# A change to a kernel

A Trainium2 kernel in Tile. Each change is traced through the code before it is run; then its result is given, and at the end why.

## The inputs

From the reference program:

~~~python
D_MODEL = 1024
BATCH = 1
SEQ = 4096
DEPTH = 1
D_PLE = 256
D_MIX = D_MODEL
D_CONV = D_MIX // 2
D_SGU = D_MIX - D_CONV
CONV_GROUPS = 8
CONV_WIDTH = 31
N_SGU_HEADS = 8
SGU_HEAD_DIM = D_SGU // N_SGU_HEADS
CHUNK = 128
LN_EPS = 1e-5
ALPHA = (2 * DEPTH) ** 0.25
BETA = (8 * DEPTH) ** -0.25
D_IN = 3 * D_CONV + 3 * D_SGU
kernel_name = "hybrid_conformer_conv_chunked_sgu_deepnorm"
_first_inputs = setup_inputs
_narrow_inputs = setup_inputs
~~~

The reference program's inputs, by name, type and shape:

~~~text
x: float32 [1, 4096, 1024]
p: float32 [1, 1, 4096, 256]
ln_emb_g: float32 [1024]
ln_emb_b: float32 [1024]
w_in: float32 [1, 1024, 3072]
conv_w: float32 [1, 31, 512]
conv_b: float32 [1, 512]
conv_ln_g: float32 [1, 512]
conv_ln_b: float32 [1, 512]
sgu_ln_g: float32 [1, 512]
sgu_ln_b: float32 [1, 512]
w_s: float32 [1, 8, 128, 128]
b_s: float32 [1, 8, 128]
w_out: float32 [1, 1024, 1024]
post_ln_g: float32 [1, 1024]
post_ln_b: float32 [1, 1024]
w_ple: float32 [1, 256, 1024]
w_ple_gate: float32 [1, 1024, 1024]
b_ple_gate: float32 [1, 1024]
~~~

## The kernel

This version passes the check below.

~~~python
from contextlib import ExitStack
import concourse.bass as bass
import concourse.tile as tile
from concourse import mybir
from concourse.masks import make_identity
from concourse._compat import with_exitstack
F32 = mybir.dt.float32
F32R = mybir.dt.float32r
AF = mybir.ActivationFunctionType
ALU = mybir.AluOpType
ADD, SUB, MUL = ALU.add, ALU.subtract, ALU.mult
PSUM = bass.MemoryType.PSUM
DRAM = bass.MemoryType.DRAM
P = 128
S = 4096
D = 1024
KT = D // P
TB = 512
NB = S // TB
C = 512
CT = C // P
W31 = 31
NE = 16
SB = 1024
NS = S // SB
HALO = NE - 1
NH = 8
HD = C // NH
NP = S // (2 * P)
EPS = 1e-5
ALPHA = 2.0 ** 0.25
ORDER = (1, 5, 6, 3, 7, 2, 4)
ROW = {1: 0, 2: 1, 3: 2, 4: 3, 5: 4, 6: 5, 7: 6}
class Background:
    def __init__(self):
        self.items = []
    def add(self, gen):
        self.items.append(gen)
    def step(self, n):
        while n > 0 and self.items:
            try:
                next(self.items[0])
                n -= 1
            except StopIteration:
                self.items.pop(0)
    def drain(self):
        while self.items:
            self.step(1)
@with_exitstack
def hybrid_layer_kernel(
    ctx: ExitStack,
    tc: tile.TileContext,
    x: bass.AP,
    pT: bass.AP,
    wq: bass.AP,
    wp: bass.AP,
    ws: bass.AP,
    cw: bass.AP,
    cb: bass.AP,
    erow: bass.AP,
    srow: bass.AP,
    crow: bass.AP,
    prow: bass.AP,
    grow: bass.AP,
    bsv: bass.AP,
    out: bass.AP,
):
    nc = tc.nc
    dma = nc.sync.dma_start
    act = nc.scalar.activation
    tt = nc.vector.tensor_tensor
    ptt = nc.gpsimd.tensor_tensor
    stt = nc.vector.scalar_tensor_tensor
    ID = AF.Identity
    const = ctx.enter_context(tc.tile_pool(name="const", bufs=1))
    dram = ctx.enter_context(tc.tile_pool(name="dram", bufs=1, space=DRAM))
    pool = ctx.enter_context(tc.tile_pool(name="pool", bufs=1))
    psum = ctx.enter_context(tc.tile_pool(name="psum", bufs=1, space=PSUM))
    def wtile(name):
        return pool.tile([P, 4, C], F32R, tag="w", name=name, bufs=14)
    def big(shape, name, dt=F32):
        return pool.tile(shape, dt, tag="big", name=name, bufs=7)
    def atile(name):
        return pool.tile([P, 4, P], F32R, tag="a", name=name, bufs=14)
    def utile(shape, name, dt=F32):
        return pool.tile(shape, dt, tag="u", name=name, bufs=7)
    def pbank(tag, name, bufs=1):
        return psum.tile([P, C], F32, tag=tag, name=name, bufs=bufs)
    def sbank(name):
        return pbank("S", name, 2)
    def quad(t):
        return t.rearrange("p (k x) -> p k x", k=4)
    def flat(t):
        return t.rearrange("p k x -> p (k x)")
    ident = const.tile([P, P], F32, name="ident")
    make_identity(nc, ident)
    nhalf = const.tile([P, 2], F32, name="nhalf")
    nc.gpsimd.memset(nhalf, -0.5)
    cw_sb = const.tile([P, CT, W31], F32, name="cw_sb")
    cs_sb = const.tile([P, CT, NE], F32, name="cs_sb")
    cb_sb = const.tile([P, CT], F32, name="cb_sb")
    bs_sb = const.tile([P, NH], F32, name="bs_sb")
    hT = [dram.tile([2, P, D], F32, name=f"hT{p}") for p in range(NP)]
    zT = [dram.tile([2, P, D], F32, name=f"zT{p}") for p in range(NP)]
    qD = [dram.tile([P, 7, C], F32, name=f"qD{p}") for p in range(NP)]
    aD = [dram.tile([CT, P, 2, SB // 2], F32, name=f"aD{b}") for b in range(NS)]
    cD = [dram.tile([CT, P, SB // P, 2, P // 2], F32, name=f"cD{b}") for b in range(NS)]
    uD = [dram.tile([4, P, C], F32, name=f"uD{b}") for b in range(NB)]
    ybD = [dram.tile([2, P, C], F32, name=f"ybD{p}") for p in range(NP)]
    azD = [dram.tile([2, P, C], F32, name=f"azD{p}") for p in range(NP)]
    twD = [None] + [dram.tile([7, P, 4, C], F32, name=f"twD{u}") for u in range(1, 5)]
    def pair(t):
        return t.rearrange("j p d -> p j d")
    def moments(halves, mv):
        st = pool.tile([P, 2, 6], F32, tag="st", name="st", bufs=4)
        for i, h in enumerate(halves):
            nc.vector.bn_stats(st[:, i, :], h)
        nc.vector.bn_aggr(mv, st[:, 0 : len(halves), :])
    def mvtile(n):
        t = pool.tile([P, 2, 2], F32, tag="mv", name="mv", bufs=6)
        return t[:, 0:n, :]
    def scale_bias(mv):
        n = mv.shape[1]
        nb = pool.tile([P, 2], F32, tag="nb", name="nb", bufs=6)
        nc.vector.tensor_scalar(mv[:, :, 1], mv[:, :, 1], EPS, None, op0=ADD)
        ptt(mv[:, :, 1], mv[:, :, 1], nhalf[:, 0:n], op=ALU.pow)
        for j in range(n):
            nc.gpsimd.tensor_scalar(
                nb[:, j : j + 1], mv[:, j, 0:1], mv[:, j, 1:2], -1.0, op0=MUL, op1=MUL
            )
        return nb
    def split_weight(stg):
        hi, lo = wtile("whi"), wtile("wlo")
        for c in range(2):
            cs = slice(2 * c, 2 * c + 2)
            act(hi[:, cs], stg[:, cs], ID)
            tt(lo[:, cs], stg[:, cs], hi[:, cs].bitcast(F32), op=SUB)
        return hi, lo
    def combos(u):
        for c in range(4):
            q = big([P, 4, C], "bq")
            for i in range(2):
                for j in range(2):
                    dma(q[:, 2 * i + j], wq[u, i, j][:, c])
            yield
            for n, k in ((1, 0), (2, 2), (3, 3)):
                dma(twD[u][ROW[n]][:, c], q[:, k])
            ptt(q[:, 0], q[:, 1], q[:, 0], op=SUB)
            dma(twD[u][ROW[5]][:, c], q[:, 0])
            yield
            ptt(q[:, 1], q[:, 3], q[:, 1], op=SUB)
            dma(twD[u][ROW[7]][:, c], q[:, 1])
            yield
            ptt(q[:, 3], q[:, 3], q[:, 0], op=SUB)
            dma(twD[u][ROW[6]][:, c], q[:, 3])
            yield
            ptt(q[:, 2], q[:, 2], q[:, 3], op=SUB)
            dma(twD[u][ROW[4]][:, c], q[:, 2])
            yield
    def load_first():
        stg = {}
        for ij in ((0, 0), (0, 1), (1, 1), (1, 0)):
            stg[ij] = big([P, 4, C], "wst")
            for c in range(2):
                cs = slice(2 * c, 2 * c + 2)
                dma(stg[ij][:, cs], wq[0][ij][:, cs])
        return stg
    def first_operands(W, stg):
        b11, b12, b22, b21 = (stg[ij] for ij in ((0, 0), (0, 1), (1, 1), (1, 0)))
        def sub(dst, a, b):
            for c in range(2):
                cs = slice(2 * c, 2 * c + 2)
                tt(dst[:, cs], a[:, cs], b[:, cs], op=SUB)
        W[1] = split_weight(b11)
        sub(b11, b12, b11)
        W[5] = split_weight(b11)
        W[3] = split_weight(b22)
        sub(b12, b22, b12)
        sub(b22, b22, b11)
        W[6] = split_weight(b22)
        W[7] = split_weight(b12)
        W[2] = split_weight(b21)
        sub(b21, b21, b22)
        W[4] = split_weight(b21)
    def left(src, eng):
        hi, lo = atile("ahi"), atile("alo")
        act(hi, src, ID)
        eng.tensor_tensor(lo, src, hi.bitcast(F32), op=SUB)
        return hi, lo
    def left_kept(p, L):
        qa, qb = big([P, 4, C], "qa"), big([P, 3, C], "qb")
        dma(qa, qD[p][:, 0:4])
        dma(qb, qD[p][:, 4:7])
        yield
        for i, n in enumerate(ORDER):
            L[n] = left(quad((qa[:, i] if i < 4 else qb[:, i - 4])), nc.gpsimd)
            yield
    def rows_left(L, rows, keep=None):
        zq = big([P, 4, C], "zq") if keep is not None else None
        def put(n, src):
            if keep is not None:
                dma(keep[:, ORDER.index(n)], flat(src))
        def turn(n, j, half):
            tp = sbank("tp")
            for kk in range(4):
                k = 4 * half + kk
                nc.tensor.transpose(
                    out=tp[:, kk * P : (kk + 1) * P], in_=rows[:, j, k * P : (k + 1) * P],
                    identity=ident,
                )
            if keep is not None:
                act(zq[:, n], tp, ID)
            return quad(tp)
        t21 = turn(2, 1, 0)
        if keep is None:
            a21 = utile([P, 4, P], "a21")
            act(a21, t21, ID)
        else:
            a21 = quad(zq[:, 2])
        yield
        t22 = turn(3, 1, 1)
        s1 = utile([P, 4, P], "s1")
        tt(s1, t22, a21, op=ADD)
        put(5, s1)
        L[5] = left(s1, nc.gpsimd)
        yield
        L[4] = left(t22, nc.vector)
        yield
        t11 = turn(0, 0, 0)
        L[1] = left(t11, nc.vector)
        yield
        s2 = utile([P, 4, P], "s2")
        tt(s2, s1, t11, op=SUB)
        put(6, s2)
        L[6] = left(s2, nc.gpsimd)
        yield
        s3 = utile([P, 4, P], "s3")
        tt(s3, t11, a21, op=SUB)
        put(7, s3)
        L[7] = left(s3, nc.gpsimd)
        yield
        t12 = turn(1, 0, 1)
        s4 = utile([P, 4, P], "s4")
        tt(s4, t12, s2, op=SUB)
        put(3, s4)
        L[3] = left(s4, nc.gpsimd)
        yield
        L[2] = left(t12, nc.vector)
        if keep is not None:
            for n, i in ((1, 0), (2, 1), (4, 3)):
                put(n, quad(zq[:, i]))
        yield
    def product(ps, n, L, W, start):
        ah, al = L[n]
        wh, wl = W[n]
        kw = dict(skip_group_check=True)
        for k in range(4):
            nc.tensor.matmul(ps, lhsT=ah[:, k, :], rhs=wh[:, k, :], start=start and k == 0, stop=False, **kw)
            nc.tensor.matmul(ps, lhsT=ah[:, k, :], rhs=wl[:, k, :], start=False, stop=False, **kw)
            nc.tensor.matmul(ps, lhsT=al[:, k, :], rhs=wh[:, k, :], start=False, stop=k == 3, **kw)
    def open_banks():
        z = atile("zero")
        nc.gpsimd.memset(z.bitcast(F32), 0.0)
        for tag in ("A", "D"):
            nc.tensor.matmul(pbank(tag, "seed"), lhsT=z[:, 0, :], rhs=flat(z), start=True, stop=True)
    anchor = []
    def group(L, W, add, to12, to22, between, scale=None):
        def plus(dst, ps, i):
            if add is None:
                act(dst, ps, ID)
            elif scale is None:
                tt(dst, ps, add[i], op=ADD)
            else:
                stt(dst, add[i], scale, ps, op0=MUL, op1=ADD)
        pb = pbank("B", "pb")
        pe = pbank("E", "pe")
        product(pb, 1, L, W, True)
        product(pe, 5, L, W, True)
        pa = pbank("A", "pa")
        plus(pa, pb, 0)
        s5 = utile([P, C], "s5")
        plus(s5, pe, 3)
        between(0)
        product(pb, 6, L, W, False)
        u2 = utile([P, C], "u2")
        plus(u2, pb, 1)
        between(1)
        product(pe, 3, L, W, False)
        anchor[:] = [tt(to12, pe, u2, op=ADD)]
        between(2)
        product(pb, 7, L, W, False)
        pd = pbank("D", "pd")
        plus(pd, pb, 2)
        anchor[:] = [tt(to22, pb, s5, op=ADD)]
        between(3)
        product(pa, 2, L, W, False)
        between(4)
        product(pd, 4, L, W, False)
        between(5)
        return pa, pd
    def conv(b, ct):
        n = SB // 2
        ca = pool.tile([P, 2, HALO + n], F32, tag="ca", name="ca", bufs=2)
        zy = pool.tile([P, HALO - 1 + n], F32, tag="zy", name="zy", bufs=1)
        if b == 0:
            nc.gpsimd.memset(ca[:, :, 0:HALO], 0.0)
        else:
            dma(ca[:, :, 0:HALO], aD[b - 1][ct][:, :, n - HALO :])
        dma(ca[:, :, HALO:], aD[b][ct])
        e, o = ca[:, 0], ca[:, 1]
        ptt(zy, e[:, 1:], o[:, 0 : HALO - 1 + n], op=SUB)
        ptt(e, e, o, op=SUB)
        even, odd = (pbank("acc", "acc", 2) for _ in range(2))
        for k in range(NE):
            w, src = cs_sb[:, ct, k : k + 1], o[:, k : k + n]
            if k == 0:
                nc.vector.tensor_scalar(even, src, w, cb_sb[:, ct : ct + 1], op0=MUL, op1=ADD)
            else:
                stt(even, src, w, even, op0=MUL, op1=ADD)
            yield
        for k in range(NE):
            if k < NE - 1:
                src = zy[:, k : k + n]
                dst = src if k == NE - 2 else odd
                stt(dst, src, cw_sb[:, ct, 2 * k + 1 : 2 * k + 2], odd if k else even, op0=MUL, op1=ADD)
                yield
            src = e[:, k : k + n]
            stt(
                src if k == NE - 1 else even, src, cw_sb[:, ct, 2 * k : 2 * k + 1], even,
                op0=MUL, op1=ADD,
            )
            yield
        for h, src in ((0, e[:, HALO:]), (1, zy[:, HALO - 1 :])):
            dma(cD[b][ct][:, :, h], src.rearrange("p (t m) -> p t m", m=P // 2))
        convolved.append((b, ct))
    convolved = []
    bg = Background()
    bg_x = Background()
    bg_w = Background()
    bg_conv = Background()
    bg_post = Background()
    def load_operands(u, W):
        for n in ORDER:
            stg = big([P, 4, C], "wst")
            dma(stg, twD[u][ROW[n]])
            W[n] = split_weight(stg)
            yield
    def broadcast(src, n, name, tile_of=big):
        t = tile_of([P, n, src.shape[-1]], name)
        for i in range(n):
            dma(t[:, i], src[i : i + 1, :].partition_broadcast(P))
        return t
    def unit(u, L, W, next_left, next_first, body, quota, conv_quota):
        for p in range(NP):
            Lnext, Wnext = {}, {}
            last = p + 1 == NP
            if not last:
                bg.add(next_left(p + 1, Lnext))
            elif next_first is not None:
                bg.add(next_first(Lnext))
                bg_w.drain()
                bg_w.add(load_operands(u + 1, Wnext))
            def between(i):
                bg.step(quota)
                bg_post.step(2)
                bg_x.step(1)
                if last and u + 1 < 5:
                    bg_w.step(2 if i == 5 else 1)
                else:
                    bg_w.step(1)
                if i in (2, 3):
                    with tc.issue_after(anchor[0].ins):
                        bg_conv.step(conv_quota)
            body(p, L, W, between)
            bg.drain()
            bg_x.drain()
            if last:
                bg_w.drain()
                W = Wnext
            L = Lnext
        return L, W
    X = {}
    def load_x(p):
        X[p] = big([P, 2, D], "xr")
        for j in range(2):
            dma(X[p][:, j], x[(2 * p + j) * P : (2 * p + j + 1) * P, :])
    def h_rows(p, eng):
        r = X[p]
        mv = mvtile(2)
        for j in (1, 0):
            moments([r[:, j, 0:C], r[:, j, C:]], mv[:, j, :])
        yield
        nb = scale_bias(mv)
        for j in (1, 0):
            act(r[:, j], r[:, j], ID, scale=mv[:, j, 1:2], bias=nb[:, j : j + 1])
            eng.tensor_tensor(r[:, j], r[:, j], eb[:, 0], op=MUL)
            eng.tensor_tensor(r[:, j], r[:, j], eb[:, 1], op=ADD)
            dma(hT[p][j], r[:, j])
            yield
    load_x(0)
    W = {}
    eb = broadcast(erow, 2, "eb")
    stg = load_first()
    for _ in h_rows(0, nc.vector):
        pass
    open_banks()
    L = {}
    for _ in rows_left(L, X.pop(0), qD[0]):
        pass
    first_operands(W, stg)
    dma(cw_sb, cw)
    nc.vector.tensor_copy(cs_sb, cw_sb[:, :, 0::2])
    tt(cs_sb[:, :, 0 : NE - 1], cs_sb[:, :, 0 : NE - 1], cw_sb[:, :, 1::2], op=ADD)
    dma(cb_sb, cb)
    dma(bs_sb, bsv)
    load_x(1)
    for _ in h_rows(1, nc.vector):
        pass
    def left_a(p, L):
        return rows_left(L, X.pop(p), qD[p])
    def a_out(p, c):
        at = big([P, CT, 2, P], "at")
        for j in range(2):
            tp = sbank("ta")
            for ct in range(CT):
                nc.tensor.transpose(
                    out=tp[:, ct * P : (ct + 1) * P], in_=c[j][:, ct * P : (ct + 1) * P],
                    identity=ident,
                )
            act(
                at[:, :, :, j * 64 : (j + 1) * 64],
                tp.rearrange("p (c h m) -> p c h m", c=CT, h=2), ID,
            )
            yield
        t0 = (p % 4) * P
        for ct in range(CT):
            dma(aD[p // 4][ct][:, :, t0 : t0 + P], at[:, ct])
        if p % 4 == 3:
            for ct in range(CT):
                bg_conv.add(conv(p // 4, ct))
    def body_a(p, L, W, between):
        if p + 2 < NP:
            load_x(p + 2)
            bg_x.add(h_rows(p + 2, nc.gpsimd))
        if p == 3:
            bg_w.add(combos(1))
        c12, c22 = utile([P, C], "c12"), utile([P, C], "c22")
        pa, pd = group(L, W, None, c12, c22, between)
        for ps, c in ((pa, c12), (pd, c22)):
            act(c, c, AF.Sigmoid)
            tt(c, ps, c, op=MUL)
        bg_post.drain()
        bg_post.add(a_out(p, (c12, c22)))
    L, W = unit(0, L, W, left_a, lambda L: left_kept(0, L), body_a, 2, 6)
    bg_post.drain()
    sgb = [broadcast(srow[i : i + 1, :], 1, "sgb", utile) for i in range(2)]
    wsx = big([P, 2, NH, P], "wsx", F32R)
    wsf = big([P, NH, P], "wsf")
    dma(wsf, ws)
    for h in range(2):
        half = wsf[64 * h : 64 * (h + 1)].rearrange("p n (i m) -> p n i m", i=2)
        nc.gpsimd.affine_select(
            out=half, in_=half, pattern=[[0, NH], [1, 2], [2, 64]], compare_op=ALU.is_ge,
            fill=0.0, base=-h, channel_multiplier=-2,
        )
    act(wsx[:, 0], wsf, ID)
    tt(wsx[:, 1], wsf, wsx[:, 0].bitcast(F32), op=SUB)
    V = {}
    def mix(b, g4, vh, vl):
        for hp in range(NH // 2):
            sp = sbank("sp").rearrange("p (i t d) -> p i t d", i=2, t=4)
            for i in range(2):
                h = 2 * hp + i
                hc = slice(h * HD, (h + 1) * HD)
                nc.tensor.matmul(sp[:, i], lhsT=wsx[:, 0, h], rhs=vh[:, :, hc], start=True, stop=False)
                nc.tensor.matmul(sp[:, i], lhsT=wsx[:, 0, h], rhs=vl[:, :, hc], start=False, stop=False)
                nc.tensor.matmul(sp[:, i], lhsT=wsx[:, 1, h], rhs=vh[:, :, hc], start=False, stop=True)
            for i in range(2):
                h = 2 * hp + i
                hc = slice(h * HD, (h + 1) * HD)
                stt(g4[:, :, hc], sp[:, i], bs_sb[:, h : h + 1], g4[:, :, hc], op0=ADD, op1=MUL)
            yield
        dma(pair(uD[b]), g4)
    def body_b(p, L, W, between):
        if p == 1:
            bg_w.add(combos(2))
        if p % 2 == 0:
            V["h"], V["l"] = big([P, 4, C], "vh", F32R), big([P, 4, C], "vl", F32R)
        c12, c22 = utile([P, C], "v1"), utile([P, C], "v2")
        def norm_v(j, v):
            i = 2 * (p % 2) + j
            act(v, v, AF.Gelu)
            mv = mvtile(1)
            moments([v], mv[:, 0, :])
            nb = scale_bias(mv)
            act(v, v, ID, scale=mv[:, 0, 1:2], bias=nb[:, 0:1])
            tt(v, v, sgb[0][:, 0], op=MUL)
            tt(v, v, sgb[1][:, 0], op=ADD)
            act(V["h"][:, i], v, ID)
            ptt(V["l"][:, i], v, V["h"][:, i].bitcast(F32), op=SUB)
        def between_b(i):
            if i == 2:
                norm_v(0, c12)
            elif i == 3:
                norm_v(1, c22)
            between(i)
        pa, pd = group(L, W, None, c12, c22, between_b)
        bg_post.drain()
        if p % 2 == 0:
            V["g"] = big([P, 4, C], "g4")
        for j, ps in ((0, pa), (1, pd)):
            act(V["g"][:, 2 * (p % 2) + j], ps, AF.Gelu)
        if p % 2 == 1:
            bg_post.add(mix(p // 2, V["g"], V["h"], V["l"]))
    L, W = unit(1, L, W, left_kept, lambda L: left_kept(0, L), body_b, 2, 6)
    bg_post.drain()
    def body_c(p, L, W, between):
        if p == 1:
            bg_w.add(combos(3))
        us = big([P, 2, C], "us")
        dma(us, pair(uD[p // 2][2 * (p % 2) : 2 * (p % 2) + 2]))
        az = big([P, 2, C], "az")
        pa, pd = group(L, W, None, az[:, 0], az[:, 1], between)
        act(az, az, AF.Silu)
        dma(pair(azD[p]), az)
        for j, ps in ((0, pa), (1, pd)):
            zz = utile([P, C], "zz")
            act(zz, ps, AF.Silu)
            ptt(us[:, j], us[:, j], zz, op=MUL)
        dma(pair(ybD[p]), us)
    Y, CZ, H = {}, {}, {}
    def load_y(p):
        b, q = p // 4, p % 4
        while (b, CT - 1) not in convolved:
            bg_conv.step(1)
        cz = big([P, 2, 2, C], "cz")
        dma(
            flat(cz[:, 0]).rearrange("p (c x) -> p c x", c=CT),
            cD[b][:, :, 2 * q : 2 * q + 2].rearrange("c p j h m -> p c (j h m)"),
        )
        dma(cz[:, 1], pair(azD[p]))
        CZ[p] = cz
        Y[p] = big([P, 2, D], "y")
        dma(Y[p][:, :, C:], pair(ybD[p]))
    def y_rows(p):
        load_y(p)
        yield
        cz, y = CZ.pop(p), Y[p]
        cc = flat(cz[:, 0]).rearrange("p (c j x) -> p c j x", c=CT, j=2)
        for j in (1, 0):
            tp = sbank("tc")
            for ct in range(CT):
                nc.tensor.transpose(
                    out=tp[:, ct * P : (ct + 1) * P],
                    in_=cc[:, ct, j],
                    identity=ident,
                )
            act(y[:, j, 0:C], tp, ID)
        yield
        mv = mvtile(2)
        for j in (1, 0):
            moments([y[:, j, 0:C]], mv[:, j, :])
        nb = scale_bias(mv)
        yield
        for j in (1, 0):
            ya = y[:, j, 0:C]
            act(ya, ya, ID, scale=mv[:, j, 1:2], bias=nb[:, j : j + 1])
            yield
            ptt(ya, ya, cgb[0][:, 0], op=MUL)
            ptt(ya, ya, cgb[1][:, 0], op=ADD)
            act(ya, ya, AF.Silu)
            ptt(ya, ya, cz[:, 1, j], op=MUL)
            yield
    def left_y(p, L):
        return rows_left(L, Y.pop(p))
    def load_h(p):
        H[p] = big([P, 2, D], "hr")
        dma(H[p], pair(hT[p]))
    def first_y(L):
        for _ in y_rows(0):
            yield
        yield from left_y(0, L)
        load_h(0)
    cgb = []
    def first_y_(L):
        for i in range(2):
            cgb.append(broadcast(crow[i : i + 1, :], 1, "cgb", utile))
        yield from first_y(L)
    L, W = unit(2, L, W, left_kept, first_y_, body_c, 2, 10)
    for _ in y_rows(1):
        pass
    def z_out(p, z):
        mv = mvtile(2)
        for j in range(2):
            moments([z[:, j, 0:C], z[:, j, C:]], mv[:, j, :])
            yield
        nb = scale_bias(mv)
        yield
        yield
        for j in range(2):
            act(z[:, j], z[:, j], ID, scale=mv[:, j, 1:2], bias=nb[:, j : j + 1])
            dma(zT[p][j], z[:, j])
            yield
    def body_d(p, L, W, between):
        if p == 1:
            bg_w.add(combos(4))
        h = H.pop(p)
        if p + 1 < NP:
            load_h(p + 1)
        if p + 2 < NP:
            bg_x.add(y_rows(p + 2))
        z = big([P, 2, D], "z")
        pa, pd = group(
            L, W, [h[:, 0, 0:C], h[:, 0, C:], h[:, 1, 0:C], h[:, 1, C:]],
            z[:, 0, C:], z[:, 1, C:], between, scale=ALPHA,
        )
        for j, ps in ((0, pa), (1, pd)):
            act(z[:, j, 0:C], ps, ID)
        bg_post.drain()
        bg_post.add(z_out(p, z))
    Z = {}
    def load_z(p):
        Z[p] = big([P, 2, D], "zr")
        dma(Z[p], pair(zT[p]))
    def z_rows(p):
        load_z(p)
        yield
        for j in (1, 0):
            ptt(Z[p][:, j], Z[p][:, j], pb_[0][:, 0], op=MUL)
            ptt(Z[p][:, j], Z[p][:, j], pb_[0][:, 1], op=ADD)
            yield
    pb_, last_const = [], []
    def first_z(L):
        pb_.append(broadcast(prow, 2, "prow"))
        last_const.append(broadcast(grow, 1, "gb")[:, 0])
        yield from z_rows(0)
        yield from rows_left(L, Z[0])
    L, W = unit(3, L, W, left_y, first_z, body_d, 2, 5)
    bg_post.drain()
    wp_hi, wp_lo = big([P, 2, D], "wph", F32R), big([P, 2, D], "wpl", F32R)
    wps = big([P, 2, D], "wps")
    dma(wps, wp.rearrange("k p e -> p k e"))
    for k in range(2):
        act(wp_hi[:, k], wps[:, k], ID)
        tt(wp_lo[:, k], wps[:, k], wp_hi[:, k].bitcast(F32), op=SUB)
    gb = last_const[0]
    for _ in z_rows(1):
        pass
    def left_z(p, L):
        return rows_left(L, Z[p])
    def body_e(p, L, W, between):
        rows = Z.pop(p)
        if p + 2 < NP:
            bg_x.add(z_rows(p + 2))
        pf = utile([P, 2, 256], "pf")
        dma(pf, pT[p])
        ph, pl = utile([P, 2, 256], "ph", F32R), utile([P, 2, 256], "pl", F32R)
        act(ph, pf, ID)
        tt(pl, pf, ph.bitcast(F32), op=SUB)
        c12, c22 = utile([P, C], "c12"), utile([P, C], "c22")
        def gate(j, half, src):
            cs = slice(half * C, (half + 1) * C)
            sg = src if half else utile([P, C], "sg")
            act(sg, src, AF.Sigmoid)
            pp = sbank("pp")
            ts = slice(j * P, (j + 1) * P)
            for k in range(2):
                for l, r in ((ph, wp_hi), (ph, wp_lo), (pl, wp_hi)):
                    nc.tensor.matmul(
                        pp, lhsT=l[:, k, ts], rhs=r[:, k, cs],
                        start=k == 0 and l is ph and r is wp_hi, stop=k == 1 and l is pl,
                    )
            tt(sg, pp, sg, op=MUL)
            tt(rows[:, j, cs], rows[:, j, cs], sg, op=ADD)
            dma(out[2 * p + j][:, cs], rows[:, j, cs])
        def between_e(i):
            if i == 3:
                gate(0, 1, c12)
            elif i == 4:
                gate(1, 1, c22)
            between(i)
        pa, pd = group(L, W, [gb[:, 0:C], gb[:, C:]] * 2, c12, c22, between_e)
        gate(0, 0, pa)
        gate(1, 0, pd)
    unit(4, L, W, left_z, None, body_e, 2, 0)
_OUT = (S // P, P, D)
def kernel(**inputs):
    import numpy as np
    import concourse.bacc as _bacc
    import concourse.tile as _tile
    from concourse import mybir as _mybir
    from concourse.bass_utils import run_bass_kernel_spmd as _run
    g = {k: np.asarray(v) for k, v in inputs.items()}
    w_in = g["w_in"][0]
    def cols(*offsets):
        return np.concatenate([w_in[:, o * C : (o + 1) * C] for o in offsets], axis=1)
    def quarters(w):
        return w.reshape(2, 4, P, 2, C).transpose(0, 3, 2, 1, 4)
    def per_part(v, n):
        return v.reshape(n, P).T
    def even_first(v, n):
        k = v.shape[n] // P
        s = v.shape[:n] + (k, P // 2, 2) + v.shape[n + 1 :]
        return v.reshape(s).swapaxes(n + 1, n + 2).reshape(v.shape)
    units = [cols(0, 1), cols(3, 4), cols(5, 2), g["w_out"][0], g["w_ple_gate"][0]]
    arrays = {
        "x": even_first(g["x"].reshape(S, D), 0),
        "pT": even_first(g["p"].reshape(S, 2 * P), 0).reshape(NP, 256, 2, P).transpose(0, 3, 2, 1),
        "wq": np.stack([quarters(w) for w in units]),
        "wp": g["w_ple"][0].reshape(2, P, D),
        "ws": even_first(even_first(g["w_s"][0].transpose(2, 0, 1), 0), 2),
        "cw": g["conv_w"][0].T.reshape(CT, P, W31).transpose(1, 0, 2),
        "cb": per_part(g["conv_b"][0], CT),
        "erow": np.stack([g["ln_emb_g"], g["ln_emb_b"]]),
        "srow": np.stack([g["sgu_ln_g"][0], g["sgu_ln_b"][0]]),
        "crow": np.stack([g["conv_ln_g"][0], g["conv_ln_b"][0]]),
        "prow": np.stack([g["post_ln_g"][0], g["post_ln_b"][0]]),
        "grow": g["b_ple_gate"][:1],
        "bsv": even_first(g["b_s"][0].T, 0),
    }
    nc = _bacc.Bacc(
        "TRN2", target_bir_lowering=False, num_devices=1, dynamic_dma_scratch_size=512
    )
    feed, args = {}, []
    for name, a in arrays.items():
        a = np.ascontiguousarray(a)
        feed[f"in_{name}"] = a
        args.append(
            nc.dram_tensor(f"in_{name}", a.shape, _mybir.dt.from_np(a.dtype), kind="ExternalInput").ap()
        )
    args.append(nc.dram_tensor("out_0", _OUT, _mybir.dt.float32, kind="ExternalOutput").ap())
    with _tile.TileContext(nc, schedule_with_timeline_sim=True) as tc:
        hybrid_layer_kernel(tc, *args)
    r = _run(nc, [feed], core_ids=[0])
    o = r.results[0]["out_0"].reshape(S // P, 2, P // 2, D)
    return o.swapaxes(1, 2).reshape(1, S, D)
~~~

## The check

Each version is built for the chip and then run in the instruction-level simulator with its race detector on. The run must end, and the outputs must be finite and agree with the reference within bounds. A version can fail by a data race, a semaphore race, a deadlock, NaN or inf, wrong values, a read of memory that it has not written, or a refusal by the build. The simulator fills memory that was never written with NaN and refuses most reads of bytes that still belong to an earlier tile. Tile gives a tile its slot at its first write; tiles of one tag take their slots in the order in which the code first writes them, while other ready work may be reordered; a deadlock over slots is found when the kernel is built.

## Change 1, to the kernel above

~~~diff
--- before.py
+++ after.py
@@ -350,7 +350,7 @@
         for i in range(n):
             dma(t[:, i], src[i : i + 1, :].partition_broadcast(P))
         return t
-    def unit(u, L, W, next_left, next_first, body, quota, conv_quota):
+    def unit(u, L, W, next_left, next_first, body, conv_quota, lag=0):
         for p in range(NP):
             Lnext, Wnext = {}, {}
             last = p + 1 == NP
@@ -361,9 +361,10 @@
                 bg_w.drain()
                 bg_w.add(load_operands(u + 1, Wnext))
             def between(i):
-                bg.step(quota)
+                bg_x.step(2 if lag else 1)
+                if i >= lag:
+                    bg.step(3 if lag else 2)
                 bg_post.step(2)
-                bg_x.step(1)
                 if last and u + 1 < 5:
                     bg_w.step(2 if i == 5 else 1)
                 else:
@@ -382,8 +383,20 @@
     X = {}
     def load_x(p):
         X[p] = big([P, 2, D], "xr")
-        for j in range(2):
+        for j in (1, 0):
             dma(X[p][:, j], x[(2 * p + j) * P : (2 * p + j + 1) * P, :])
+    def first_rows():
+        r = X[0]
+        for j in (1, 0):
+            mv = mvtile(1)
+            moments([r[:, j, 0:C], r[:, j, C:]], mv[:, 0, :])
+            nb = scale_bias(mv)
+            act(r[:, j], r[:, j], ID, scale=mv[:, 0, 1:2], bias=nb[:, 0:1])
+            for half in (0, 1):
+                v = r[:, j, half * C : (half + 1) * C]
+                tt(v, v, eb[:, 0, half * C : (half + 1) * C], op=MUL)
+                tt(v, v, eb[:, 1, half * C : (half + 1) * C], op=ADD)
+            dma(hT[0][j], r[:, j])
     def h_rows(p, eng):
         r = X[p]
         mv = mvtile(2)
@@ -401,8 +414,7 @@
     W = {}
     eb = broadcast(erow, 2, "eb")
     stg = load_first()
-    for _ in h_rows(0, nc.vector):
-        pass
+    first_rows()
     open_banks()
     L = {}
     for _ in rows_left(L, X.pop(0), qD[0]):
@@ -451,7 +463,7 @@
             tt(c, ps, c, op=MUL)
         bg_post.drain()
         bg_post.add(a_out(p, (c12, c22)))
-    L, W = unit(0, L, W, left_a, lambda L: left_kept(0, L), body_a, 2, 6)
+    L, W = unit(0, L, W, left_a, lambda L: left_kept(0, L), body_a, 6)
     bg_post.drain()
     sgb = [broadcast(srow[i : i + 1, :], 1, "sgb", utile) for i in range(2)]
     wsx = big([P, 2, NH, P], "wsx", F32R)
@@ -512,14 +524,20 @@
             act(V["g"][:, 2 * (p % 2) + j], ps, AF.Gelu)
         if p % 2 == 1:
             bg_post.add(mix(p // 2, V["g"], V["h"], V["l"]))
-    L, W = unit(1, L, W, left_kept, lambda L: left_kept(0, L), body_b, 2, 6)
+    L, W = unit(1, L, W, left_kept, lambda L: left_kept(0, L), body_b, 6)
     bg_post.drain()
     def body_c(p, L, W, between):
         if p == 1:
             bg_w.add(combos(3))
-        us = big([P, 2, C], "us")
+        if p == NP - 3:
+            for i in range(2):
+                cgb.append(broadcast(crow[i : i + 1, :], 1, "cgb", utile))
+            load_y(0)
+        elif p >= NP - 2:
+            bg_x.add(y_rows(p - NP + 2))
+        ua = big([P, 2, 2, C], "ua")
+        us, az = ua[:, 0], ua[:, 1]
         dma(us, pair(uD[p // 2][2 * (p % 2) : 2 * (p % 2) + 2]))
-        az = big([P, 2, C], "az")
         pa, pd = group(L, W, None, az[:, 0], az[:, 1], between)
         act(az, az, AF.Silu)
         dma(pair(azD[p]), az)
@@ -528,7 +546,12 @@
             act(zz, ps, AF.Silu)
             ptt(us[:, j], us[:, j], zz, op=MUL)
         dma(pair(ybD[p]), us)
-    Y, CZ, H = {}, {}, {}
+        if p == NP - 2:
+            load_y(1)
+        elif p == NP - 1:
+            load_h(0)
+            load_y(2)
+    Y, CZ, H, cgb = {}, {}, {}, []
     def load_y(p):
         b, q = p // 4, p % 4
         while (b, CT - 1) not in convolved:
@@ -543,8 +566,6 @@
         Y[p] = big([P, 2, D], "y")
         dma(Y[p][:, :, C:], pair(ybD[p]))
     def y_rows(p):
-        load_y(p)
-        yield
         cz, y = CZ.pop(p), Y[p]
         cc = flat(cz[:, 0]).rearrange("p (c j x) -> p c j x", c=CT, j=2)
         for j in (1, 0):
@@ -576,19 +597,7 @@
     def load_h(p):
         H[p] = big([P, 2, D], "hr")
         dma(H[p], pair(hT[p]))
-    def first_y(L):
-        for _ in y_rows(0):
-            yield
-        yield from left_y(0, L)
-        load_h(0)
-    cgb = []
-    def first_y_(L):
-        for i in range(2):
-            cgb.append(broadcast(crow[i : i + 1, :], 1, "cgb", utile))
-        yield from first_y(L)
-    L, W = unit(2, L, W, left_kept, first_y_, body_c, 2, 10)
-    for _ in y_rows(1):
-        pass
+    L, W = unit(2, L, W, left_kept, lambda L: left_y(0, L), body_c, 10)
     def z_out(p, z):
         mv = mvtile(2)
         for j in range(2):
@@ -609,6 +618,8 @@
             load_h(p + 1)
         if p + 2 < NP:
             bg_x.add(y_rows(p + 2))
+        if p + 2 >= NP:
+            bg_x.add(z_rows(p + 2 - NP))
         z = big([P, 2, D], "z")
         pa, pd = group(
             L, W, [h[:, 0, 0:C], h[:, 0, C:], h[:, 1, 0:C], h[:, 1, C:]],
@@ -618,39 +629,41 @@
             act(z[:, j, 0:C], ps, ID)
         bg_post.drain()
         bg_post.add(z_out(p, z))
+        if p + 3 < NP:
+            load_y(p + 3)
+        elif p + 3 == NP:
+            pb_.append(broadcast(prow, 2, "prow"))
+            load_z(0)
+        elif p + 2 == NP:
+            load_z(1)
     Z = {}
     def load_z(p):
         Z[p] = big([P, 2, D], "zr")
         dma(Z[p], pair(zT[p]))
     def z_rows(p):
-        load_z(p)
-        yield
         for j in (1, 0):
             ptt(Z[p][:, j], Z[p][:, j], pb_[0][:, 0], op=MUL)
             ptt(Z[p][:, j], Z[p][:, j], pb_[0][:, 1], op=ADD)
             yield
-    pb_, last_const = [], []
+    pb_ = []
+    def left_z(p, L):
+        return rows_left(L, Z[p])
     def first_z(L):
-        pb_.append(broadcast(prow, 2, "prow"))
-        last_const.append(broadcast(grow, 1, "gb")[:, 0])
-        yield from z_rows(0)
-        yield from rows_left(L, Z[0])
-    L, W = unit(3, L, W, left_y, first_z, body_d, 2, 5)
+        yield from left_z(0, L)
+    L, W = unit(3, L, W, left_y, first_z, body_d, 5, 2)
     bg_post.drain()
+    gb = broadcast(grow, 1, "gb")[:, 0]
     wp_hi, wp_lo = big([P, 2, D], "wph", F32R), big([P, 2, D], "wpl", F32R)
     wps = big([P, 2, D], "wps")
     dma(wps, wp.rearrange("k p e -> p k e"))
-    for k in range(2):
-        act(wp_hi[:, k], wps[:, k], ID)
-        tt(wp_lo[:, k], wps[:, k], wp_hi[:, k].bitcast(F32), op=SUB)
-    gb = last_const[0]
-    for _ in z_rows(1):
-        pass
-    def left_z(p, L):
-        return rows_left(L, Z[p])
+    def split_wp():
+        for k in range(2):
+            act(wp_hi[:, k], wps[:, k], ID)
+            tt(wp_lo[:, k], wps[:, k], wp_hi[:, k].bitcast(F32), op=SUB)
     def body_e(p, L, W, between):
         rows = Z.pop(p)
         if p + 2 < NP:
+            load_z(p + 2)
             bg_x.add(z_rows(p + 2))
         pf = utile([P, 2, 256], "pf")
         dma(pf, pT[p])
@@ -674,6 +687,8 @@
             tt(rows[:, j, cs], rows[:, j, cs], sg, op=ADD)
             dma(out[2 * p + j][:, cs], rows[:, j, cs])
         def between_e(i):
+            if i == 1 and p == 0:
+                split_wp()
             if i == 3:
                 gate(0, 1, c12)
             elif i == 4:
@@ -682,7 +697,7 @@
         pa, pd = group(L, W, [gb[:, 0:C], gb[:, C:]] * 2, c12, c22, between_e)
         gate(0, 0, pa)
         gate(1, 0, pd)
-    unit(4, L, W, left_z, None, body_e, 2, 0)
+    unit(4, L, W, left_z, None, body_e, 0)
 _OUT = (S // P, P, D)
 def kernel(**inputs):
     import numpy as np
~~~

### Trace

1. The diff, in order.
 - `unit`: the parameter `quota` goes and `lag` comes. `bg_x` now steps before `bg`. With `lag=2`, `bg_x` takes 2 steps and `bg` takes 3 steps from i=2.
 - `load_x`: halves are loaded in the order 1, 0. `first_rows()` replaces `h_rows(0, nc.vector)` and touches `X[0]`, tags mv, nb, st, and `hT[0]`.
 - `body_c`: `us` and `az` become one tile `ua` (tag big). `cgb` (tag u) and `load_y(0)` come at p=13, `y_rows` at p=14 and 15, `load_y(1)` after 14, `load_h(0)` and `load_y(2)` after 15.
 - `y_rows` and `z_rows` lose their loads. `first_y` and `first_y_` are removed.
 - `body_d`: `z_rows(p + 2 - NP)` at p=14, 15. At the end come `load_y(p + 3)`, or `prow` with `load_z(0)`, or `load_z(1)`.
 - `gb` moves after unit 3. The split of `wps` moves into `split_wp()`, called at i=1 of p=0 in unit 4. `load_z(p + 2)` moves to the start of `body_e`.

2. `first_rows`. For j=1: `moments` fills `mv[:, 0, :]`, `scale_bias(mv)` has n=1, and it writes `nb[:, 0:1]`, which is the column that the `act` reads. The pow uses `nhalf[:, 0:1]`, written by a memset. `eb[:, 0, half*C:(half+1)*C]` is [P, 512] against `v` [P, 512]. Both halves are scaled and shifted before the DMA to `hT[0][j]`. All operands are in SBUF on DVE. Values match `h_rows`.

3. New names, by who writes them first. In unit 2, p=13 does `load_y(0)`, which fills `CZ[0]` and `Y[0]`, and p=14 adds `y_rows(0)`, which `bg_x.drain()` finishes. At p=15 `left_y(0, L)` pops `Y[0]`, already processed, while `y_rows(1)` pops `CZ[1]`, loaded at the end of p=14. Unit 3 at p=0 pops `Y[1]` (drained) and runs `y_rows(2)` on the load from the end of unit 2. Later trips use `load_y(p + 3)`: p=0 loads 3, p=6 loads 9, p=12 loads 15. The left columns of `Y` are written by `act(y[:, j, 0:C], tp, ID)` before any transpose of them. This closes.

4. Does `while (b, CT - 1) not in convolved` spin forever? One conv has 16 + 31 = 47 yields, so 16 convs have 752. Unit 0 steps 144 from p=4, unit 1 steps 192, unit 2 steps 320: 656 in total. Unit 3 adds 10 per trip, reaching 756 in p=9. `load_y(12)` is called at the end of p=9, so b=3 is already complete. Even otherwise the items exist and the loop would finish them.

5. DRAM reads: `load_y(1)` and `load_y(2)` read `azD` and `ybD` of pairs 1 and 2, written by `body_c` at those trips. `load_z(0)` at unit 3 p=13 reads `zT[0]`, whose `z_out(0)` was emitted at p=1. `load_z(1)` is similar. Tile orders these by its dependency tracking.

6. Tag big (7 slots), unit 2. At p=14: `cz0`, `Y0`, `ua`, `qa`, `qb` = 5. At p=15: `Y0`, `cz1`, `Y1`, `ua`, one `wst` = 5, then `H0`, `cz2`, `Y2` after `Y0` and `cz1` are finished. It fits. Tag u at p=15: `cgb` 2, `s5` and `u2`, and at most 3 from `rows_left` (`a21`, `s1`, `s2`) = 7. It fits.

7. Tag big, unit 3, middle trip. Live when `z(p)` is first written in `tt(to12, pe, u2...)`'s scaled-add trip: `Y(p+1)`, `cz(p+2)`, `Y(p+2)`, `H(p)`, `H(p+1)`, `z(p-1)`, `z(p)` = 7. While `combos(4)` runs (from p=1) its `bq` makes 8. Is that a cycle? `z(p-1)` is finished by the acts and DMAs of `z_out`, and `cz(p+2)` by the `ptt` on `cz[:, 1, j]`. Neither reads `z(p)` nor needs a later big tile, so these are ready work that can go ahead and release a slot. It costs time only.

8. Unit 3, last trips. At p=14: `Y15`, `H14`, `H15`, `z13`, `prow`, `Z0`, `z14` = 7. At p=15: `H15`, `z14`, `prow`, `Z0`, `Z1`, `z15`, one `wst` = 7. Both fit. `z_rows(0)` is drained at p=14, before `first_z` starts on `Z[0]` at p=15.

9. Between units 3 and 4, with `bg_post.drain()` done, every `z` tile can be released. The tiles that remain needed are `prow` (`z_rows` uses it up to p=13 of unit 4), `Z0` and `Z1` (`rows = Z.pop(p)` for p=0, 1). First writes then come in code order:
 - `gb = broadcast(grow, 1, "gb")`: `broadcast` has `tile_of=big`, so this is a big tile, used by every group of unit 4. Count 4.
 - `dma(wps, ...)`: count 5. `wp_hi` and `wp_lo` are only created here; no slot is taken until a write.
 - unit 4, `body_e(0)`: `load_z(p + 2)` writes `Z2`. Count 6.
 - `between_e(1)` calls `split_wp()`: `act(wp_hi[:, 0], wps[:, 0], ID)` writes `wph`. Count 7.
 - `tt(wp_lo[:, k], wps[:, k], wp_hi[:, k].bitcast(F32), op=SUB)` writes `wpl`. Count 8, against `bufs=7`.

10. As in step 7, can one of the seven be released without `wpl`?
 - `prow`: needed by `z_rows(3)` onwards, whose `Z3` is a big tile first written after `wpl`. No.
 - `gb`: read by the groups of p=1 and later, which follow the tag order and whose `gate`s need `wpl`. Its last reader is in p=15, after tiles `Z3` to `Z15` in tag order. No.
 - `wps`: read by this very `tt`, and again for k=1. No.
 - `wph`: read by this `tt` and by the `pp` matmuls that take `wp_hi`. No.
 - `Z0`: its last accesses are `tt(rows[:, j, cs], rows[:, j, cs], sg, op=ADD)` and the DMA to `out`. `sg` comes from `pp`, and `pp` accumulates `(ph, wp_hi), (ph, wp_lo), (pl, wp_hi)`, so it needs `wpl`. No.
 - `Z1` and `Z2`: same chain in `body_e(1)` and `body_e(2)`. No.
 Every holder waits for `wpl`, and `wpl` waits for a holder.

11. Could the order be otherwise? The move of the split into `between_e(1)` puts `Z2`, loaded at the head of `body_e`, ahead of `wph` and `wpl`. First writes of one tag keep code order, so `wpl` cannot overtake `Z2`. In the old code the split came before `Z1` and `Z2`: `prow`, `gb`, `Z0`, `wps`, `wph`, `wpl` = 6, `Z1` = 7, and `wps` was free before `Z2`. The count of 7 then agrees with `bufs=7`; the new order has one more.

12. Remaining places: tag u in unit 4 keeps its order, since `split_wp` uses none. The operands of `split_wp` are SBUF on ACT and DVE, legal as before. No PSUM tag changes its first-writer pattern beyond the order of `tc` and `tp` in S, and each of those is evacuated at once.

13. Weighing: data, names and engine legality close. The one fault is in steps 9 and 10: eight big tiles must be held at once in seven slots, on every schedule. It is expected to be met at build time as a slot deadlock, before any simulated value exists.

Verdict before the run: it deadlocks (chance of passing: 5 in 100).

### Result

The version deadlocked.

~~~text
DeadlockException: Deadlock detected!
Tile wpl_13696 (needed by I-13774, InstTensorTensor from kernel.py::662) is waiting for a slot of tag 'big' of pool 'pool' (bufs=7); all of that tag's slots are held by gb_13693, prow_13252, wph_13695, wps_13697, zr_13255, zr_13438, zr_13699.
Tile pp_13895 (needed by I-13896, InstMatmult from kernel.py::682) is waiting for a slot of tag 'S' of pool 'psum' (bufs=2); all of that tag's slots are held by pp_13833, pp_13871.
Tile ph_13921 (needed by I-13923, InstActivation from kernel.py::671) is waiting for a slot of tag 'u' of pool 'pool' (bufs=7); all of that tag's slots are held by c12_13707, c22_13708, pf_13919, ph_13703, pl_13704, sg_13893, sg_13905.
If the tiles on a line above must be live at the same time, raise bufs= for their tag or give some of them another tag.
  line 747, in kernel: with _tile.TileContext(nc, schedule_with_timeline_sim=True) as tc:
~~~

## Trying a fix

Steps 9 to 11 found it. The message's first line names `wpl_13696` waiting while the seven big slots hold gb, prow, wph, wps and three zr tiles, `Z0`, `Z1`, `Z2`. The pp and ph lines are likely followers. A repair must put the first write of `wpl` before that of `Z2`.

~~~diff
--- before.py
+++ after.py
@@ -663,5 +663,5 @@
     def body_e(p, L, W, between):
         rows = Z.pop(p)
-        if p + 2 < NP:
+        if 0 < p < NP - 2:
             load_z(p + 2)
             bg_x.add(z_rows(p + 2))
@@ -690,4 +690,6 @@
             if i == 1 and p == 0:
                 split_wp()
+                load_z(2)
+                bg_x.add(z_rows(2))
             if i == 3:
                 gate(0, 1, c12)
~~~

At the split, `prow`, `gb`, `Z0`, `Z1`, `wps`, `wph` and `wpl` make seven. `Z2` then waits only for `wps`, whose last read is the second subtraction of `split_wp()`. Later trips hold `prow`, `gb`, `wph`, `wpl` and three `Z` tiles, again seven. `z_rows(2)` is still drained before `left_z(2, L)` starts in trip 1. The risk left is a fault in the simulated run, which the build failure hid; the trace and a recount show none. Chance of passing: 88 in 100.

The patched version passed the check.

The forecast held: the build orders all tiles, and the simulated run ends with outputs in bounds; the patched version was not run on a chip. The patch cures the fault. It gives up part of the early load in trip 0: `Z2` waits for the split and its rows start later. "A repair must" is too narrow: `gb` in tag `ca`, free after the convolutions, would also leave seven in `big`.

## Why change 1 failed

The deciding rule, from the check's text: a tile gets its slot at its first write, in code order within a tag. So a tile whose first write comes later in the code cannot pass an earlier one. At each first write, the tag needs a slot for that tile and one for every earlier tile whose last use depends on that write or on a first write after it.

In the kernel before the change, the split ran before `z_rows(1)`, so `wps` was released before `Z[2]` was written.

On a chip. The build stops while the instructions are being ordered, so no program exists and nothing reaches a chip.

The trace in hindsight. The forecast before the run was right. Step 9 decided it with "Count 8, against `bufs=7`", and the conclusions of steps 10 and 11 hold. The result settles that `Z2` is not overtaken by `wpl`. No tile of units 2 or 3 is reported waiting, in keeping with steps 6 to 8. The values claimed in steps 2 and 3 were not run in the failing version, since the build stopped; the patched version keeps those lines and its outputs agree with the reference. Step 12's remark on the PSUM tag S, "each of those is evacuated at once", is false for `tp`: in `rows_left`, `t11` is read by `left(t11, nc.vector)`, by `s2` after one `yield` and by `s3` after another, and `t22` and `t12` are also read across a `yield`. This did not decide the result, and the patched version passes with those reads as they are.

To carry over. When a load is hoisted or a weight split is deferred within one slot tag, list that tag's first writes in code order. At each one, count the tile being written and the earlier tiles whose last use depends on that write or on a later first write of the tag; the count must not exceed `bufs`.
